# A change to a kernel

A Trainium2 kernel in raw Bass. Each change is traced through the code before it is run; then its result is given, and at the end why.

## The inputs

From the reference program:

~~~python
D_MODEL = 1024
BATCH = 1
SEQ = 512
DEPTH = 2
PLE_DIM = 256
N_EVEN = (DEPTH + 1) // 2
N_ODD = DEPTH // 2
A_WIDTH = D_MODEL // 2
A_GROUPS = 4
A_GROUP_DIM = A_WIDTH // A_GROUPS
A_CHUNK = 128
B_HEADS = 4
B_HEAD_DIM = (D_MODEL // 2) // B_HEADS
B_WIDTH = B_HEADS * B_HEAD_DIM
B_CONV = 4
B_CHUNK = 64
C_HEADS = 8
C_HEAD_DIM = D_MODEL // (2 * C_HEADS)
C_VALUE_DIM = 2 * C_HEAD_DIM
Q_BLOCK = 128
D_FF = 4 * D_MODEL
EVEN_IN = 2 * A_WIDTH + 4 * B_WIDTH + 2 * B_HEADS
NORM_EPS = 1e-6
RES_SCALE = 0.5
N_MIXERS = 2
N_GLA = (DEPTH + 1) // 2
N_NSA = DEPTH // 2
ROPE_THETA = 10000.0
NEG = -1e30
BIG = 1e9
GLA_HEADS = 4
GLA_DK = D_MODEL // 2 // GLA_HEADS
GLA_DV = D_MODEL // GLA_HEADS
GLA_QK = GLA_HEADS * GLA_DK
GLA_V = GLA_HEADS * GLA_DV
GLA_GATE_RANK = 16
GLA_GATE_NORMALIZER = 16.0
GLA_CHUNK = 64
GLA_IN = 2 * GLA_QK + GLA_V + GLA_GATE_RANK + GLA_V
NSA_HEADS = 16
NSA_GROUPS = 4
NSA_HPG = NSA_HEADS // NSA_GROUPS
NSA_DH = D_MODEL // NSA_HEADS
CMP_BLOCK = 32
def setup_inputs(seed=0):
    out = dict(first_inputs(seed))
    for name, value in second_inputs(seed + 1).items():
        if name != "x":
            out[name + "_2"] = value
    return out
def setup_inputs(seed=0):
    import zlib
    import numpy as np
    out = dict(_drawn_inputs(seed))
    spreads = {}
    factors = {'ln_ple': 3.231,
     'gla_b_gk_2': 8.0,
     'nsa_b_gate_2': 8.0,
     'nsa_pe_k_2': 52.506,
     'nsa_pe_v_2': 6.289}
    for name, (base, spread) in spreads.items():
        noise = np.random.default_rng([zlib.crc32(name.encode()), seed]).standard_normal(out[name].shape)
        drawn = base * np.exp(spread * noise) if base else spread * noise
        out[name] = __import__('jax').numpy.asarray(drawn.astype(out[name].dtype))
    for name, factor in factors.items():
        out[name] = (out[name] * factor).astype(out[name].dtype)
    return out
~~~

## The kernel

This version passes the check below. Parts that the changes do not touch are left out, as marked.

~~~python
import math
from contextlib import ExitStack
import numpy as np
import concourse.bass as bass
from concourse import mybir
F32 = mybir.dt.float32
# ... lines 7 to 12 stand in the diff
NEG = -1.0e30
# ... lines 14 to 20 left out
N_NM, N_P, N_DA, N_DB, N_N = 0, 512, 640, 896, 1152
N_CM, N_CN, N_BD, N_IR, N_INV, N_N2 = 0, 128, 256, 260, 264, 266
# ... lines 23 to 58 left out
    for par in range(2):
# ... lines 60 to 81 left out
    def T(w, c0, c1, k0=0, k1=8):
# ... lines 83 to 86 left out
        def up(q):
            F(I["w_mlp1"][i], 1024 * q, 1024 * q + 1024)
# ... lines 89 to 136 left out
    def wait_ge(self, *a, **k):
        return self
# ... lines 139 to 143 left out
        self.do, self.name, self.seen, self.made, self.table = do, name, {}, 0, "ln_exp"
    def wait_ge(self, sem, n):
        if sem is not None and self.seen.get(sem.name, 0) < n:
            self.seen[sem.name] = n
            self.do.wait_ge(sem, n)
class Book:
# ... lines 150 to 155 left out
    def put(self, event, name, n):
        assert not self.known or self.value[event] == (name, n), event
        assert self.known or event not in self.value, event
        self.value[event] = (name, n)
    def up(self, name, *event, by=1):
        self.n[name] = self.n.get(name, 0) + by
        if event:
            self.put(event, name, self.n[name])
        return self.sem(name), by
# ... lines 165 to 167 left out
    def at(self, *event):
        if not self.known:
            return None, 0
        name, n = self.value[event]
        return self.sem(name), n
# ... lines 173 to 176 left out
class Banks:
    def __init__(self, book):
        self.book, self.where = book, {}
# ... lines 180 to 189 stand in the diff
        if keep:
            self.kept.add(b)
        return b
    def drop(self, *job):
        self.kept.discard(self.where[job][0])
    def empty(self, *job):
        b, n = self.where[job]
        return self.book.sem(f"bank{b}_read"), n - 1
    def filled(self, *job):
        return self.book.sem(f"bank{self.where[job][0]}_full"), 1
    def full(self, *job):
        b, n = self.where.get(job, (0, 1))
        return self.book.sem(f"bank{b}_full"), n
    def read(self, *job):
        return self.book.sem(f"bank{self.where[job][0]}_read"), 1
    def free(self, *job):
# ... lines 206 to 211 stand in the diff
    out = [("rows", ("full", "columns"))]
    def norm(n):
        out.extend(((("nt", n, t, h), ("xl", n, t, h)) for t in range(4) for h in range(2)))
    def mlp(l):
        out.extend((("hid", l, q, m), ("hid_lo", l, q, m)) for q in range(4) for m in range(8))
# ... lines 217 to 225 stand in the diff
                    out.extend((("nt", n, u, h), ("xl", n, u, h)) for h in range(2))
# ... lines 227 to 258 left out
    before = None
    for kind, pair in (("kc", 0), ("kc", 1), ("vc", 0), ("vc", 1), ("ks", 0), ("ks", 1), ("kw", 0), ("kw", 1)):
        if before:
            rotated(*before)
        out.append((("rk", kind, pair), ("full", "rda" if kind == "vc" else "rdb", kind, pair, 1)))
# ... lines 264 to 275 stand in the diff
    with ExitStack() as ctx:
        def sb(name, shape, dt=F32):
            return ctx.enter_context(nc.sbuf_tensor(name, shape, dt))
        book = Book(lambda name: ctx.enter_context(nc.semaphore(name)))
        ps = Banks(book)
        up, at, now = book.up, book.at, book.now
        H = sb("H", [128, 4, 1024])
        XH = sb("XH", [128, 8, 512], FR)
        XL = sb("XL", [128, 8, 512], FR)
        NR, NS_ = 2, 3
        RAW = sb("RAW", [128, NR, 2048])
        WH = sb("WH", [128, NS_, 1024], FR)
        WL = sb("WL", [128, NS_, 1024], FR)
        CB = sb("CB", [128, C_N])
        CS = sb("CS", [128, 1152])
        XN = sb("XN", [128, 2, 1024])
        TM = sb("TM", [128, 4, 512])
        COL = sb("COL", [128, 158])
        ST = sb("ST", [128, 304])
        with nc.sbuf_tensor("AR", [128, 12, 2048], F32) as AR:
            pass
        with nc.sbuf_tensor("HP", [128, 2, 2, 8, 512], FR) as HP:
            pass
# ... lines 299 to 305 stand in the diff
        EPSC = CB[:, C_EPS:C_EPS + 1]
        LNQC = CB[:, C_LNQ:C_LNQ + 1]
# ... lines 308 to 312 left out
        def slot(i, n=1):
            return AR[:, i:i + n, :].rearrange("p a b -> p (a b)")
        def col(r, n=1):
            return COL[:, r:r + n]
        def b1(ap, n):
            return ap.unsqueeze(1).broadcast_to([ap.shape[0], n, ap.shape[1]])
        def b2(ap, n):
            return ap.unsqueeze(2).broadcast_to([ap.shape[0], ap.shape[1], n])
        def quad(ap):
            return ap.rearrange("p (h t) -> p h t", h=4)
        turn = turns()
        tm_at = {name: i for i, (name, _) in enumerate(turn)}
        def tm(*name):
            return TM[:, tm_at[name] % 4, :]
        def tm_clear(*name):
# ... lines 328 to 335 left out
        def bank(*job):
            return PS[ps.where[job][0]]
        def tt(x, o, a, b, op):
            return x.do.tensor_tensor(o, a, b, op)
        def ts(x, o, a, s1, s2, op0, op1=None):
            if op1 is None:
                return x.do.tensor_scalar(o, a, s1, None, op0)
            return x.do.tensor_scalar(o, a, s1, s2, op0, op1)
        def stt(x, o, a, s, b, op0, op1):
            return x.do.scalar_tensor_tensor(out=o, in0=a, scalar=s, in1=b, op0=op0, op1=op1)
        def act(a, o, i, func, **kw):
            if func in (ACT.Ln, ACT.Exp):
                if a.table != "ln_exp":
                    a.do.preload_act_table_set("natural_log_exp_and_others")
                a.table = "ln_exp"
            elif func not in (ACT.Square, ACT.Copy, ACT.Abs, ACT.Relu):
                a.table = func
            return a.do.activation(o, i, func, **kw)
        def step(x, instruction):
            instruction.then_inc(*up(x.name + "_step"))
            x.wait_ge(*now(x.name + "_step"))
# ... lines 357 to 360 left out
        for u, (kind, src) in enumerate(plan):
            n = {"F": 2, "T": 2, "P": 2, "V": 2, "S": 1}[kind]
            parts += [(u, i, n) for i in range(n)]
        first_part = {}
# ... lines 365 to 397 left out
        def dve_weights(v, upto):
            while v.made <= upto and v.made < len(parts):
                j = v.made
                r, hi, lo = part_views(j)
# ... lines 402 to 407 left out
        def part(p, kind):
            j = p.made
            assert plan[parts[j][0]][0] == kind, (j, kind)
            p.made += 1
            _, hi, lo = part_views(j)
            return j, hi, lo
        def three(xs, ws, n):
            for k in range(n):
                (ah, al), (bh, bl) = xs(k), ws(k)
                yield ah, bh
                yield ah, bl
                yield al, bh
        def chain(p, o, pairs, start=True, stop=True):
            pairs = list(pairs)
            for i, (l, r) in enumerate(pairs):
                m = p.do.matmul(o, l, r, start=start and i == 0, stop=stop and i == len(pairs) - 1)
            return m
        def several(p, job, items, keep=False):
            b = ps.take(*job, keep=keep)
            p.wait_ge(*ps.empty(*job))
            for o, l, r in items(PS[b]):
                m = p.do.matmul(o, l, r, start=True, stop=True)
            m.then_inc(*ps.filled(*job))
        def turned(p, job, items):
            b = ps.take(*job)
            p.wait_ge(*ps.empty(*job))
            for o, i in items(PS[b]):
                m = p.do.transpose(o, i, IDT[0:i.shape[0], 0:i.shape[0]])
# ... lines 436 to 441 stand in the diff
            j, hi, lo = part(p, kind)
            b = ps.take(*job, keep=keep)
            p.wait_ge(*at("w", j))
            p.wait_ge(*ps.empty(*job))
            chain(p, PS[b][0:hi.shape[2], :], three(lambda k: (hi[:, k, :], lo[:, k, :]), xs_feat, 8)).then_inc(
# ... lines 447 to 449 left out
        def feats_first(p, jobs, n, kinds="FFF"):
            got = [part(p, kind) for kind in kinds]
            bs = [ps.take(*job) for job in jobs]
            for half in range(2):
                c = slice(256 * half, 256 * half + 256)
                for t in (2 * half, 2 * half + 1):
                    p.wait_ge(*at("xl", n, t, 1))
                for (j, hi, lo), b, job in zip(got, bs, jobs):
                    p.wait_ge(*at("w", j))
                    p.wait_ge(*ps.empty(*job))
                    m = chain(p, PS[b][0:hi.shape[2], c],
                              three(lambda k: (hi[:, k, :], lo[:, k, :]), lambda k: xs_feat(k, c), 8))
                    if half:
# ... lines 463 to 479 stand in the diff
                    for i, (w, hi, lo) in enumerate(got):
                        kk, N = hi.shape[1], hi.shape[2]
                        done = j + i == n_parts - 1
                        if j + i == 0:
                            p.wait_ge(*ps.empty(*job))
                        p.wait_ge(*at("w", w))
                        ready(p, j + i, t)
                        m = chain(p, o[:, 0:N], three(lambda k: (xs[0][:, kk * (j + i) + k, c], xs[1][:, kk * (j + i) + k, c]),
                                                      lambda k: (hi[:, k, :], lo[:, k, :]), kk), j + i == 0, done)
# ... lines 489 to 499 stand in the diff
                j += n
        def normed(n):
            def ready(p, j, t):
                p.wait_ge(*at("xl", n, t, 1))
# ... lines 504 to 798 left out
        VB, KD, AT, QK, X, Y, M = nv(9), nv(10), nv(11), nv(1), nv(7), nv(8), nv(5)
# ... lines 800 to 1328 left out
        MXC = [ST[:, 16 + 8 * i:24 + 8 * i] for i in range(NB)]
# ... lines 1330 to 1359 left out
            def scores(u):
                h, q = o_units[u]
                nk = o_width(u)
                for r in range(2):
                    p.wait_ge(*ps.free("oq", 0, h))
                    p.wait_ge(*ps.free("oq", 1, h))
                    several(p, ("os", u, r), lambda b: [(b[:, 0:nk], OQ[64 * r:64 * r + 64, h, 128 * q:128 * q + 128],
                                                         OK[64 * r:64 * r + 64, h, 0:nk])])
# ... lines 1368 to 1584 left out
        def dve_out_add(v, i, t):
            Y, _ = out_slots(i)
# ... lines 1587 to 1595 left out
        CN = slot(11)[:, 1536:1536 + N_N2]
# ... lines 1597 to 1902 left out
        NM = CS[:, N_NM:N_NM + 512]
# ... lines 1904 to 1906 left out
        NQ = slot(0, 2).rearrange("p (m t) -> p m t", m=8)
        KS, KW = quad(slot(2)), quad(slot(3))
        VS = slot(4)[:, 0:1024].rearrange("p (t n) -> p t n", t=4)
        VW = slot(4)[:, 1024:2048].rearrange("p (t n) -> p t n", t=4)
        NZ = slot(5, 2).rearrange("p (m t) -> p m t", m=8)
# ... lines 1912 to 1914 left out
        KC = XN[:, 0, 0:128]
        VC = slot(11)[:, 512:1536].rearrange("p (g e d) -> p g e d", g=4, e=4)
        W2 = XN[:, 1, 0:256].rearrange("p (s k d) -> p s k d", s=2, k=2)
        HD = XN[:, 0, 256:768].rearrange("p (s k c) -> p s k c", s=2, k=2)
# ... lines 1919 to 1958 stand in the diff
            turned(p, ("few_t", "n"), lambda b: [
# ... lines 1960 to 1963 left out
            def rotate_q(m):
                p.wait_ge(*ps.free("nq", m))
                p.wait_ge(*at("c_nsa"))
# ... lines 1967 to 1989 left out
            for i, kind in enumerate(n_steps):
# ... lines 1991 to 1997 left out
                if not kind:
                    br = i // 7
                    toks(p, ("nvv", br), normed(NSA), 2, "V")
                    if br:
# ... lines 2002 to 2006 left out
                        chain(p, PS[b][:, 0:128], [(W2D[:, m, :, :].rearrange("p e d -> p (e d)"), HD[:, 0, m, :])
                                                   for m in range(2)]).then_inc(*ps.filled(*job))
# ... lines 2009 to 2011 left out
            p.wait_ge(*ps.empty("vcb"))
            p.wait_ge(*at("w2_v"))
            for g in range(4):
                p.wait_ge(*at("r4", g))
                r4 = tm("r4", g)[:, 0:256].rearrange("p (k e c) -> p k e c", k=2, e=4)
# ... lines 2017 to 2079 stand in the diff
            act(a, GT, GT, ACT.Sigmoid).then_inc(*up("n_gates", "n_gates"))
            for m in range(8):
                a.wait_ge(*ps.full("nq", m))
                a.wait_ge(*tm_clear("rq", m))
                act(a, tm("rq", m), bank("nq", m)[:, :], ACT.Copy, scale=64 ** -0.5).then_inc(*ps.read("nq", m))
# ... lines 2085 to 2098 left out
            for i, kind in enumerate(n_steps):
# ... lines 2100 to 2106 left out
                else:
                    br = i // 7
# ... lines 2109 to 2116 left out
            def z_gate(m):
                z = NZ[:, m, :]
                a.wait_ge(*ps.full("nz", m))
                a.wait_ge(*ps.full("cmp", 1, 1))
                step(a, act(a, z, bank("nz", m)[:, :], ACT.Exp, scale=-1.0))
                step(a, act(a, z, z, ACT.Ln, bias=ONEC))
# ... lines 2123 to 2164 stand in the diff
            dve_weights(v, first_part["ns",] + 2)
            v.wait_ge(*ps.full("ns"))
            v.wait_ge(*tm_clear("few", "n"))
# ... lines 2168 to 2171 left out
            tt(v, GT.rearrange("p (t n) -> p t n", t=4), bank("few_t", "n")[:, 0:192].rearrange("p (t n) -> p t n", t=4),
               b1(GB, 4), ALU.add).then_inc(*ps.read("few_t", "n"))
# ... lines 2174 to 2249 left out
                        v.do.tensor_copy(KC, bank("keys")[:, 0:128]).then_inc(*ps.read("keys"))
# ... lines 2251 to 2257 left out
            def z_gate(m):
                z = NZ[:, m, :]
                v.wait_ge(*at("nz_sig", m))
                tt(v, z, bank("nz", m)[:, :], z, ALU.mult).then_inc(*ps.read("nz", m))
                dve_weights(v, first_part["nz", m] + 3)
            z_gate(0)
            v.wait_ge(*ps.full("vcb"))
# ... lines 2265 to 2361 stand in the diff
            load(g, "pe_v", ("pe_v",), PE_R[16:32, :], I["nsa_pe_v_2"].rearrange("a (l r) d -> (a l) (r d)", r=2))
            load(g, "gate_bias", ("gate_bias",), GB, I["nsa_b_gate_2"][0].partition_broadcast(128))
            load(g, "w2_k", ("w2_k",), W2[:, 0, :, :], I["nsa_ck_w2_2"][0].rearrange("(k p) d -> p k d", p=128))
            load(g, "w2_v", ("w2_v",), W2[:, 1, :, :], I["nsa_cv_w2_2"][0].rearrange("(k p) d -> p k d", p=128))
# ... lines 2366 to 2372 stand in the diff
                    (R_O, 8, I["ln_mix_o"].rearrange("a (k p) -> (a k) p", p=128), 0, 128),
# ... lines 2374 to 2449 left out
        def sync_program(s):
            load(s, "c_base", ("c_base",), CB[:, :], K["c_base"])
# ... lines 2452 to 2461 stand in the diff
            program(Engine(Tally(), name))
# ... lines 2463 to 2494 left out
~~~

## The check

Each version is built for the chip and then run in the instruction-level simulator with its race detector on. The run must end, and the outputs must be finite and agree with the reference within bounds. A version can fail by a data race, a semaphore race, a deadlock, NaN or inf, wrong values, a read of memory that it has not written, or a refusal by the build. The simulator fills memory that was never written with NaN and refuses most reads of bytes that still belong to an earlier tile.

## Change 1, to the kernel above

~~~diff
--- before.py
+++ after.py
@@ -7,6 +7,7 @@
 I32 = mybir.dt.int32
 U32 = mybir.dt.uint32
 FR = mybir.dt.float32r
+BF = mybir.dt.bfloat16
 ALU = mybir.AluOpType
 ACT = mybir.ActivationFunctionType
 AX = mybir.AxisListType
@@ -180,10 +181,12 @@
         self.restart()
     def restart(self):
         self.next, self.fills, self.kept = 0, [0] * 8, set()
-    def take(self, *job, keep=False):
-        while self.next in self.kept:
-            self.next = (self.next + 1) % 8
-        b, self.next = self.next, (self.next + 1) % 8
+    def take(self, *job, keep=False, bank=None):
+        if bank is None:
+            while self.next in self.kept:
+                self.next = (self.next + 1) % 8
+            bank, self.next = self.next, (self.next + 1) % 8
+        b = bank
         self.fills[b] += 1
         assert self.where.get(job, (b, self.fills[b])) == (b, self.fills[b]), job
         self.where[job] = (b, self.fills[b])
@@ -206,6 +209,7 @@
         b, n = self.where.get(job, (0, 1))
         return self.book.sem(f"bank{b}_read"), n
 EVEN, MLP0, PLE0, ODD, MLP1, PLE1, GLA, NSA = range(8)
+TILES = (0, 1, 2, 3), (3, 2, 1, 0)
 def odd_feats():
     return [(j, m + i) for m in (0, 2, 4, 6) for j in range(2) for i in range(2)]
 def turns():
@@ -217,9 +221,9 @@
     def squared(i, c, t):
         out.append((("ysq", i, c, t), ("ysq", i, c, t)))
     def out_norm(i, n):
-        for t in range(4):
+        for t in TILES[i]:
             squared(i, 0, t)
-        for t in range(4):
+        for t in TILES[i]:
             squared(i, 1, t)
             if n is not None:
                 for u in ([t - 1] if t else []) + ([3] if t == 3 else []):
@@ -264,12 +268,7 @@
         before = kind, pair
     rotated(*before)
     out.extend((("r4", g), ("full", "vcb")) for g in range(4))
-    for i in range(132):
-        if i >= 3 and (i - 3) % 8 == 7:
-            out.append((("nv", i - 3), ("oo", i - 3)))
-        if i >= 36 and i % 32 == 5:
-            out.extend((("mix", (i - 37) // 32, f), ("mx", (i - 37) // 32, f)) for f in range(2))
-    out.extend((("mix", 3, f), ("mx", 3, f)) for f in range(2))
+    out.extend((("mix", q, f), ("mx", q, f)) for f in range(2) for q in (3, 2, 1, 0))
     out_norm(1, None)
     return out
 def bass_decoder_pair(nc, I, K, out):
@@ -299,7 +298,8 @@
         with nc.sbuf_tensor("PP0", [128, 20480], F32):
             with nc.sbuf_tensor("PP", [128, 2, 2, 512], FR) as PP:
                 pass
-        PS = [ctx.enter_context(nc.psum_tensor(f"PS{i}", [128, 512], F32)) for i in range(8)]
+        PSUM = ctx.enter_context(nc.psum_tensor("PSUM", [128, 8, 512], F32))
+        PS = [PSUM[:, i, :] for i in range(8)]
         IDT = CB[:, C_ID:C_ID + 128]
         ONE = CB[:, C_ONE:C_ONE + 128]
         UTR = CB[:, C_U:C_U + 128]
@@ -436,6 +436,22 @@
             m.then_inc(*ps.filled(*job))
         def xs_feat(k, c=slice(0, 512)):
             return XH[:, k, c], XL[:, k, c]
+        def feat_slowly(p, job, n, bank, count):
+            for t in range(4):
+                p.wait_ge(*at("xl", n, t, 1))
+            j, hi, lo = part(p, "F")
+            first_part[job] = j
+            ps.take(*job, bank=bank)
+            p.wait_ge(*at("w", j))
+            p.wait_ge(*ps.empty(*job))
+            pairs = list(three(lambda k: (hi[:, k, :], lo[:, k, :]), xs_feat, 8))
+            for i, (l, r) in enumerate(pairs):
+                if i and i % count == 0:
+                    yield
+                m = p.do.matmul(PS[bank], l, r, start=i == 0, stop=i == len(pairs) - 1)
+            m.then_inc(*ps.filled(*job))
+            book.put(("used", j), f"bank{bank}_full", ps.where[job][1])
+            yield
         def feat(p, job, n, kind="F", keep=False):
             for t in range(4):
                 p.wait_ge(*at("xl", n, t, 1))
@@ -463,17 +479,18 @@
                         m.then_inc(*ps.filled(*job))
                         book.put(("used", j), f"bank{b}_full", ps.where[job][1])
                         first_part[job] = j
-        def toks(p, tag, ready, n_parts=4, kind="T", xs=None, tail=False, head=False, mid=(), after=None):
+        def toks(p, tag, ready, n_parts=4, kind="T", xs=None, tail=False, head=False, mid=(), after=None,
+                 tiles=(0, 1, 2, 3), banks=(None,) * 4):
             xs, mid = xs or (XH, XL), list(mid)
             for t in range(4):
-                ps.take(*tag, t, keep=True)
+                ps.take(*tag, t, keep=True, bank=banks[t])
             j = 0
             while j < n_parts:
                 n = min(3, n_parts) if (head and j == 0) or (tail and j == n_parts - min(3, n_parts)) else 1
                 got = [part(p, kind) for _ in range(n)]
                 if j == 0:
                     first_part[tag] = got[0][0]
-                for t in range(4):
+                for t in tiles:
                     job = (*tag, t)
                     o = bank(*job)
                     c = slice(128 * t, 128 * t + 128)
@@ -489,11 +506,11 @@
                         if done:
                             m.then_inc(*ps.filled(*job))
                             ps.drop(*job)
-                            if t == 3:
+                            if t == tiles[3]:
                                 book.put(("used", w), f"bank{ps.where[job][0]}_full", ps.where[job][1])
-                        elif t == 3:
+                        elif t == tiles[3]:
                             m.then_inc(*up("w_used", "used", w))
-                    if mid and (n > 1 or t == 3):
+                    if mid and (n > 1 or t == tiles[3]):
                         mid.pop(0)()
                     if after and j + n == n_parts:
                         after(t)
@@ -1919,40 +1936,45 @@
         W2D = XN[:, 1, 256:512].rearrange("p (k e d) -> p k e d", k=2, e=2)
         F = slot(9).rearrange("p (l g c) -> p l g c", l=16, g=4)
         W1 = slot(5, 2).rearrange("p (l n) -> p l n", l=16)
-        OO = [slot(7)[:, 1024 * i:1024 * i + 1024] for i in range(2)]
-        NS = 4
-        NSB = [slot(8)[:, 512 * i:512 * i + 512] for i in range(NS)]
-        PT = [slot(9)[:, 512 * i:512 * i + 512].rearrange("p (c q) -> p c q", c=4) for i in range(4)]
-        PC = slot(11)[:, 0:512].rearrange("p (h c) -> p h c", h=16)
-        PCT = slot(10)[:, 0:512]
-        CMX, CRC = ST[:, 208:224], ST[:, 224:240]
-        MX = ST[:, 240:304].rearrange("p (c i) -> p c i", i=16)
-        n_units = [(q, br, h) for q in range(4) for br in range(2) for h in range(16)]
-        NU = len(n_units)
+        PT = [slot(9)[:, 1024 * i:1024 * i + 1024].rearrange("p (r n) -> p r n", r=2) for i in range(2)]
+        NSB = [slot(i // 2 + 7)[:, 1024 * (i % 2):1024 * (i % 2) + 1024].rearrange("p (r n) -> p r n", r=2) for i in range(3)]
+        PC = slot(11)[:, 0:256].rearrange("p (h c) -> p h c", h=8)
+        PCT = slot(10)[:, 0:256]
+        IDB = CS[:, 0:64].bitcast(BF)
+        NMB = CS[:, 64:128].bitcast(BF)
+        NEGM, SUMS, SHARE = ([ST[:, b + 8 * i:b + 8 * i + 8] for i in range(2)] for b in (208, 224, 240))
+        CMX, CRC = ST[:, 256:264], ST[:, 264:272]
+        ACC, MORE = 6, 7
+        BESIDE = (4, 2, 1, 1)
+        n_at = [(f, q, br, 4 * f + m) for f in range(2) for q in (3, 2, 1, 0)
+                for br, m in [(None, 0)] + [(b, m) for b in range(2) for m in range(0, 4, BESIDE[q])]]
+        NT = len(n_at)
+        ends = {i: x[:2] for i, x in enumerate(n_at) if i == NT - 1 or n_at[i + 1][:2] != x[:2]}
+        splits = {31: (0, 3), 32: (0, 2), 33: (0, 1), 34: (0, 0)}
+        splits.update({i + 2: x for i, x in ends.items() if x[0]})
         n_steps = [("kc", 0), ("kc", 1), ("vc", 0), ("vc", 1), ("ks", 0), ("ks", 1), None, ("kw", 0), ("kw", 1), None]
         pieces = {2: (0, 0), 3: (0, 1), 4: (0, 2), 7: (1, 0), 8: (1, 1), 9: (1, 2)}
-        def n_width(u):
-            return 128 * (n_units[u][0] + 1)
         def gates(q):
             return GT[:, 48 * q:48 * q + 48].rearrange("p (h e) -> p h e", e=3)
         def value_gather(x, g):
             x.wait_ge(*ps.free("rda", "vc", g // 2, g % 2))
-        def nsa_round(i, scores, masked, exps, turn_, values, z_gate, z_feat, compressed, mixed):
-            for stage, u in ((scores, i + 2), (masked, i + 1), (exps, i), (turn_, i - 1), (values, i - 3)):
-                if stage and 0 <= u < NU:
-                    stage(u)
-            if z_gate and 1 <= i < 8:
-                z_gate(i)
-            if z_feat and 0 <= i < 7:
-                z_feat(i + 1)
-            if compressed and 0 <= i < 8 and i % 2 == 0 and compressed[i // 2]:
-                compressed[i // 2](0)
-            if compressed and 16 <= i % 32 < 24 and i % 2 == 0 and 0 <= i < 96 and compressed[(i % 32 - 16) // 2]:
-                compressed[(i % 32 - 16) // 2](i // 32 + 1)
-            if mixed and i >= 36 and i % 32 == 5:
-                mixed((i - 5) // 32 - 1)
+        def nsa_step(i, stages):
+            for stage, ahead in stages:
+                if 0 <= i + ahead < NT:
+                    stage(i + ahead)
+        def view(u):
+            f, q, br, m = n_at[u]
+            n, nk = BESIDE[q], 128 * (q + 1)
+            b = 2 * (u % 2)
+            return PSUM[:, b:b + 2, 0:n * nk].rearrange("p r (m k) -> p r m k", m=n)
+        def shares(u):
+            f, q, br, m = n_at[u]
+            n, nk = BESIDE[q], 128 * (q + 1)
+            return NSB[u % 3][:, :, 0:n * nk].rearrange("p r (m k) -> p r m k", m=n)
+        def few_heads(ap, n):
+            return ap[:, 0:2 * n].rearrange("p (r m) -> p r m", r=2)
         def mixed_ready(p, j, t):
-            p.wait_ge(*at("mx", t, 1))
+            p.wait_ge(*at("mx", t, j // 2))
         def pe_nsa(p):
             feats_first(p, [("ns",), ("nq", 0), ("nq", 1)], NSA, "SFF")
             p.wait_ge(*ps.free("ns"))
@@ -2017,63 +2039,100 @@
                 m = chain(p, PS[b][:, 64 * g:64 * g + 64], [(r4[:, m, :, :].rearrange("p e c -> p (e c)"), W2[:, 1, m, :])
                                                             for m in range(2)])
             m.then_inc(*ps.filled("vcb"))
-            def logits_c(q):
-                p.wait_ge(*ps.free("keys"))
+            def scores(u):
+                f, q, br, m0 = n_at[u]
+                n, nk = BESIDE[q], 128 * (q + 1)
+                cs = slice(128 * q, 128 * q + 128)
                 p.wait_ge(*at("q", 7))
-                for par in range(2):
-                    several(p, ("lc", q, par), lambda b: [
-                        (b[:, 32 * j:32 * j + 32], NQ[64 * par:64 * par + 64, j, 128 * q:128 * q + 128],
-                         KC[64 * par:64 * par + 64, 32 * (j // 2):32 * (j // 2) + 32]) for j in range(8)])
-            def turn_c(q):
-                p.wait_ge(*at("pc", q))
-                turned(p, ("pct", q), lambda b: [
-                    (b[:, 128 * g:128 * g + 128], PC[:, 4 * g:4 * g + 4, :].rearrange("p h c -> p (h c)")) for g in range(4)])
-            def values_c(q):
-                p.wait_ge(*ps.free("pct", q))
-                p.wait_ge(*ps.free("vcb"))
-                for f in range(2):
-                    several(p, ("vcq", q, f), lambda b: [
-                        (b[:, 256 * j:256 * j + 256], PCT[:, 128 * (2 * f + j):128 * (2 * f + j) + 128],
-                         VC[:, 2 * f + j, :, :].rearrange("p e d -> p (e d)")) for j in range(2)])
-            def scores(u):
-                q, br, h = n_units[u]
-                nk = n_width(u)
-                p0 = 64 * (h % 2)
-                p.wait_ge(*at("q", 7))
-                p.wait_ge(*at("kv", "kw", 3))
-                several(p, ("sc", u), lambda b: [(b[:, 0:nk], NQ[p0:p0 + 64, h // 2, 128 * q:128 * q + 128],
-                                                  (KS, KW)[br][p0:p0 + 64, h // 4, 0:nk])])
+                for r in range(2):
+                    ps.take("sc", u, r, bank=2 * (u % 2) + r)
+                    p.wait_ge(*ps.empty("sc", u, r))
+                o = [bank("sc", u, r) for r in range(2)]
+                if br is None:
+                    p.wait_ge(*ps.free("keys"))
+                    for j in range(4):
+                        for r in range(2):
+                            h = slice(64 * r, 64 * r + 64)
+                            x = p.do.matmul(o[r][:, 32 * j:32 * j + 32], NQ[h, m0 + j, cs],
+                                            KC[h, 32 * ((m0 + j) // 2):32 * ((m0 + j) // 2) + 32], start=True, stop=True)
+                            if j == 3:
+                                x.then_inc(*ps.filled("sc", u, r))
+                    return
+                p.wait_ge(*at("kv", "kw" if br else "ks", 3))
+                p.wait_ge(*at("mask"))
+                for j in range(n):
+                    for r in range(2):
+                        h = slice(64 * r, 64 * r + 64)
+                        p.do.matmul(o[r][:, nk * j:nk * j + nk], NQ[h, m0 + j, cs], (KS, KW)[br][h, (m0 + j) // 2, 0:nk],
+                                    start=j == 0, stop=False, skip_group_check=True)
+                for r in range(2):
+                    p.do.matmul(o[r][:, 0:n * nk].rearrange("p (m k) -> p m k", m=n)[:, :, nk - 128:nk], IDB, b1(NMB, n),
+                                start=False, stop=True, skip_group_check=True).then_inc(*ps.filled("sc", u, r))
             def turn_(u):
-                p.wait_ge(*at("n_exp", u))
-                several(p, ("pt", u), lambda b: [(b[:, 128 * c:128 * c + 128], NSB[u % NS][:, 128 * c:128 * c + 128], IDT)
-                                                 for c in range(n_units[u][0] + 1)])
+                f, q, br, m0 = n_at[u]
+                n, nk = BESIDE[q], 128 * (q + 1)
+                p.wait_ge(*at("share", u))
+                for r in range(2 if br is not None else 1):
+                    job = ("pb", u, r)
+                    o = PS[ps.take(*job, bank=4 + r)]
+                    p.wait_ge(*ps.empty(*job))
+                    if br is None:
+                        for g in range(2):
+                            x = p.do.transpose(o[:, 128 * g:128 * g + 128],
+                                               PC[:, 4 * g:4 * g + 4, :].rearrange("p h c -> p (h c)"), IDT)
+                    else:
+                        for c in range(q + 1):
+                            for j in range(n):
+                                x = p.do.transpose(o[:, 128 * (c * n + j):128 * (c * n + j) + 128],
+                                                   NSB[u % 3][:, r, nk * j + 128 * c:nk * j + 128 * c + 128], IDT)
+                    x.then_inc(*ps.filled(*job))
             def values(u):
-                q, br, h = n_units[u]
-                job = ("nv", u - h % 8)
-                if h % 8 == 0:
-                    ps.take(*job, keep=True)
+                f, q, br, m0 = n_at[u]
+                n = BESIDE[q]
+                job = ("acc", f, q)
+                if br is None:
+                    o = PS[ps.take(*job, bank=ACC)]
                     p.wait_ge(*ps.empty(*job))
-                p.wait_ge(*ps.free("pt", u))
-                p.wait_ge(*ps.free("nvv", 1, 3))
-                m = chain(p, bank(*job)[:, 64 * (h % 8):64 * (h % 8) + 64],
-                          [(PT[u % 4][:, c, :], (VS, VW)[br][:, c, 64 * (h // 4):64 * (h // 4) + 64]) for c in range(q + 1)])
-                if h % 8 == 7:
-                    m.then_inc(*ps.filled(*job))
-                    book.put(("pt_used", u), f"bank{ps.where[job][0]}_full", ps.where[job][1])
-                    ps.drop(*job)
+                    p.wait_ge(*ps.free("pb", u, 0))
+                    p.wait_ge(*ps.free("vcb"))
+                    for j in range(4):
+                        x = p.do.matmul(o[:, 128 * j:128 * j + 128],
+                                        VC[:, (m0 + j) // 2, 2 * (j % 2):2 * (j % 2) + 2, :].rearrange("p e d -> p (e d)"),
+                                        PCT[:, 128 * (j // 2):128 * (j // 2) + 128], start=j == 0, stop=False,
+                                        skip_group_check=True)
                 else:
-                    m.then_inc(*up("pt_used", "pt_used", u))
-            def mixed(q):
-                p.wait_ge(*at("oo", 32 * q + 31))
-                for f in range(2):
-                    turned(p, ("mt", q, f), lambda b: [
-                        (b[:, 128 * c:128 * c + 128], OO[q % 2][:, 512 * f + 128 * c:512 * f + 128 * c + 128])
-                        for c in range(4)])
-            for i in range(-2, NU + 4):
-                nsa_round(i, scores, None, None, turn_, values, None, lambda m: feat(p, ("nz", m), NSA),
-                          (logits_c, None, turn_c, values_c), mixed)
-            toks(p, ("yo", 1, 0), mixed_ready, head=True, mid=[lambda: mixed(3)])
-            toks(p, ("yo", 1, 1), mixed_ready, tail=True)
+                    o = bank(*job)
+                    for r in range(2):
+                        p.wait_ge(*ps.free("pb", u, r))
+                    p.wait_ge(*ps.free("nvv", br, 3))
+                    for c in range(q + 1):
+                        for j in range(0, n, 2):
+                            w = min(n, 2)
+                            g, l = (m0 + j) // 2, m0 + j - 4 * f
+                            for r in range(2):
+                                x = p.do.matmul(o[64 * r:64 * r + 64, 128 * l:128 * (l + w)], (VS, VW)[br][:, c, 64 * g:64 * g + 64],
+                                                PT[u % 2][:, r, 128 * (c * n + j):128 * (c * n + j + w)], start=False,
+                                                stop=u in ends and c == q, skip_group_check=True)
+                if u in ends:
+                    x.then_inc(*ps.filled(*job))
+                    book.put(("pt_used", u), f"bank{ACC}_full", ps.where[job][1])
+                else:
+                    x.then_inc(*up("pt_used", "pt_used", u))
+            def more():
+                for m in range(2, 8):
+                    yield from feat_slowly(p, ("nz", m), NSA, MORE, 5)
+            rest = more()
+            def step_(i):
+                nsa_step(i, ((scores, 2), (turn_, 0), (values, -1)))
+                if 0 <= i < 30:
+                    next(rest)
+            step_(-2)
+            feat(p, ("nz", 1), NSA)
+            for i in range(-1, NT - 2):
+                step_(i)
+            toks(p, ("yo", 1, 0), mixed_ready, head=True, mid=[lambda: step_(NT - 2), lambda: step_(NT - 1), lambda: step_(NT)],
+                 tiles=TILES[1], banks=(0, 1, 2, 3))
+            toks(p, ("yo", 1, 1), mixed_ready, tail=True, tiles=TILES[1], banks=(4, 5, 6, 7))
         def act_nsa(a):
             act_weights(a, first_part["ns",] + 5)
             a.wait_ge(*ps.free("few_t", "n"))
@@ -2123,42 +2182,54 @@
                 act(a, z, z, ACT.Exp, scale=-1.0).then_inc(*up("nz_sig", "nz_sig", m))
                 act_weights(a, first_part["nz", m] + 3)
             z_gate(0)
-            def logits_c(q):
-                a.wait_ge(*at("pc_less", q))
-                act(a, PC, PC, ACT.Exp).then_inc(*up("pc_exp", "pc_exp", q))
-            def turn_c(q):
-                if q:
-                    a.wait_ge(*ps.full("vcq", q - 1, 1))
-                a.wait_ge(*ps.full("pct", q))
-                a.do.copy(PCT, bank("pct", q)[:, :]).then_inc(*ps.read("pct", q))
             def exps(u):
-                x = NSB[u % NS][:, 0:n_width(u)]
-                a.wait_ge(*at("n_masked", u))
-                act(a, x, x, ACT.Exp, bias=MX[:, 1, u % 16:u % 16 + 1], accum_out=MX[:, 2, u % 16:u % 16 + 1]).then_inc(
-                    *up("n_exp", "n_exp", u))
+                f, q, br, m0 = n_at[u]
+                a.wait_ge(*at("negmax", u))
+                if br is None:
+                    act(a, PC, PC, ACT.Exp).then_inc(*up("n_exp", "n_exp", u))
+                    return
+                if u >= 3:
+                    a.wait_ge(*ps.full("pb", u - 3, 1 if n_at[u - 3][2] is not None else 0))
+                n = BESIDE[q]
+                for r in range(2):
+                    for j in range(n):
+                        x = act(a, shares(u)[:, r, j, :], view(u)[:, r, j, :], ACT.Exp, bias=NEGM[u % 2][:, r * n + j:r * n + j + 1],
+                                accum_out=SUMS[u % 2][:, r * n + j:r * n + j + 1])
+                    x.then_inc(*ps.read("sc", u, r))
             def turn_(u):
-                if u % 2:
-                    q = n_units[u][0]
-                    if u >= 4:
-                        a.wait_ge(*at("pt_used", u - 4))
-                    a.wait_ge(*ps.full("pt", u))
-                    a.do.copy(PT[u % 4][:, 0:q + 1, :],
-                              bank("pt", u)[:, 0:128 * (q + 1)].rearrange("p (c n) -> p c n", n=128)).then_inc(*ps.read("pt", u))
-            def mixed(q):
-                for f in range(2):
-                    a.wait_ge(*ps.free("mt", q, f))
-                    a.do.copy(XH[:, 4 * f:4 * f + 4, 128 * q:128 * q + 128], quad(tm("mix", q, f))).then_inc(
-                        *up("mx_hi", "mx_hi", q, f))
-            for i in range(-2, NU + 4):
-                nsa_round(i, None, None, exps, turn_, None, z_gate, None, (logits_c, None, turn_c, None), mixed)
+                f, q, br, m0 = n_at[u]
+                a.wait_ge(*ps.full("pb", u, 0))
+                if br is None:
+                    if u:
+                        a.wait_ge(*at("pt_used", max(x for x in range(u) if n_at[x][2] is None)))
+                    a.do.copy(PCT, bank("pb", u, 0)[:, 0:256]).then_inc(*ps.read("pb", u, 0))
+                    return
+                if u >= 2:
+                    a.wait_ge(*at("pt_used", u - 2))
+                w = 128 * BESIDE[q] * (q + 1)
+                a.do.copy(PT[u % 2][:, 0, 0:w], bank("pb", u, 0)[:, 0:w]).then_inc(*ps.read("pb", u, 0))
+            def split_(f, q):
+                a.wait_ge(*at("mixed", q, f))
+                a.wait_ge(*ps.full("nz", 7))
+                a.do.copy(XH[:, 4 * f:4 * f + 4, 128 * q:128 * q + 128], quad(tm("mix", q, f))).then_inc(
+                    *up("mx_hi", "mx_hi", q, f))
+            def step_(i):
+                if i in splits:
+                    split_(*splits[i])
+                if 0 < i <= 30 and i % 5 == 0:
+                    z_gate(1 + i // 5)
+                nsa_step(i, ((turn_, 0), (exps, 2)))
+            step_(-2)
+            z_gate(1)
+            for i in range(-1, NT + 2):
+                step_(i)
             j = first_part["yo", 1, 0]
-            mixed(3)
             act_weights(a, j + 5)
-            for t in range(4):
+            for t in TILES[1]:
                 act_out_square(a, 1, 0, t)
             act_weights(a, j + 6)
             act_weights(a, first_part["yo", 1, 1] + 3)
-            for t in range(4):
+            for t in TILES[1]:
                 act_out_square(a, 1, 1, t)
                 act_out_scale(a, 1, t)
         def dve_nsa(v):
@@ -2265,97 +2336,99 @@
             for g in range(4):
                 m = tt(v, VC[:, g, :, :], b1(bank("vcb")[:, 64 * g:64 * g + 64], 4), b2(CN[:, N_BD:N_BD + 4], 64), ALU.mult)
             m.then_inc(*ps.read("vcb"))
-            def logits_c(q):
-                if q:
-                    v.wait_ge(*ps.full("pct", q - 1))
-                for par in range(2):
-                    v.wait_ge(*ps.full("lc", q, par))
-                    tt(v, PC[:, par:16:2, :], bank("lc", q, par)[:, 0:256].rearrange("p (h c) -> p h c", h=8),
-                       b1(CN[:, N_CN + 32 * q:N_CN + 32 * q + 32], 8), ALU.add).then_inc(*ps.read("lc", q, par))
-                v.wait_ge(*ps.free("lc", q, 0))
-                v.wait_ge(*ps.free("lc", q, 1))
+            def most(u):
+                f, q, br, m0 = n_at[u]
+                for r in range(2):
+                    v.wait_ge(*ps.full("sc", u, r))
+                if br is not None:
+                    v.do.tensor_reduce(few_heads(NEGM[u % 2], BESIDE[q]), view(u), AX.X, ALU.max, negate=True).then_inc(
+                        *up("negmax", "negmax", u))
+                    return
+                if u:
+                    v.wait_ge(*ps.full("pb", max(x for x in range(u) if n_at[x][2] is None), 0))
+                for r in range(2):
+                    tt(v, PC[:, r:8:2, :], bank("sc", u, r)[:, 0:128].rearrange("p (h c) -> p h c", h=4),
+                       b1(CN[:, N_CN + 32 * q:N_CN + 32 * q + 32], 4), ALU.add).then_inc(*ps.read("sc", u, r))
+                for r in range(2):
+                    v.wait_ge(*ps.free("sc", u, r))
                 step(v, v.do.tensor_reduce(CMX, PC, AX.X, ALU.max))
-                tt(v, PC, PC, b2(CMX, 32), ALU.subtract).then_inc(*up("pc_less", "pc_less", q))
-            def sums_c(q):
-                v.wait_ge(*at("pc_exp", q))
-                tt(v, PC, PC, b1(CN[:, N_CM + 32 * q:N_CM + 32 * q + 32], 16), ALU.mult).then_inc(*up("pc", "pc", q))
-                v.wait_ge(*at("pc", q))
-                step(v, v.do.tensor_reduce(CMX, PC, AX.X, ALU.add))
-                step(v, ts(v, CMX, CMX, CN[:, N_IR + q:N_IR + q + 1], None, ALU.add))
-                step(v, v.do.reciprocal(CRC, CMX))
+                tt(v, PC, PC, b2(CMX, 32), ALU.subtract).then_inc(*up("negmax", "negmax", u))
+            def scale(u):
+                f, q, br, m0 = n_at[u]
+                n = BESIDE[q]
                 v.wait_ge(*at("n_gates"))
-                tt(v, CRC, CRC, gates(q)[:, :, 0], ALU.mult).then_inc(*up("c_scale", "c_scale", q))
-            def values_c(q):
-                v.wait_ge(*at("c_scale", q))
-                if q >= 2:
-                    v.wait_ge(*ps.full("mt", q - 2, 1))
-                for f in range(2):
-                    v.wait_ge(*ps.full("vcq", q, f))
-                    tt(v, OO[q % 2][:, 512 * f:512 * f + 512].rearrange("p (h d) -> p h d", h=8),
-                       bank("vcq", q, f)[:, :].rearrange("p (h d) -> p h d", h=8), b2(CRC[:, 8 * f:8 * f + 8], 64),
-                       ALU.mult).then_inc(*ps.read("vcq", q, f))
-            def masked(u):
-                nk = n_width(u)
-                x, mx, ng = NSB[u % NS][:, 0:nk], MX[:, 0, u % 16:u % 16 + 1], MX[:, 1, u % 16:u % 16 + 1]
-                if u >= NS:
-                    v.wait_ge(*ps.full("pt", u - NS))
-                v.wait_ge(*ps.full("sc", u))
-                v.do.tensor_tensor_reduce(out=x, in0=bank("sc", u)[:, 0:nk], in1=NM[:, 512 - nk:512], scale=1.0,
-                                          scalar=-3.0e38, op0=ALU.add, op1=ALU.max, accum_out=mx).then_inc(*ps.read("sc", u))
-                v.wait_ge(*ps.free("sc", u))
-                ts(v, ng, mx, -1.0, None, ALU.mult).then_inc(*up("n_masked", "n_masked", u))
+                if br is None:
+                    v.wait_ge(*at("n_exp", u))
+                    step(v, tt(v, PC, PC, b1(CN[:, N_CM + 32 * q:N_CM + 32 * q + 32], 8), ALU.mult))
+                    step(v, v.do.tensor_reduce(CMX, PC, AX.X, ALU.add))
+                    step(v, ts(v, CMX, CMX, CN[:, N_IR + q:N_IR + q + 1], None, ALU.add))
+                    if u:
+                        v.wait_ge(*at("share", max(x for x in range(u) if n_at[x][2] is None)))
+                    step(v, v.do.reciprocal(CRC, CMX))
+                    tt(v, CRC, CRC, gates(q)[:, 8 * f:8 * f + 8, 0], ALU.mult).then_inc(*up("n_scale", "n_scale", u))
+                    return
+                for r in range(2):
+                    v.wait_ge(*ps.free("sc", u, r))
+                if u >= 2:
+                    v.wait_ge(*at("share", u - 2))
+                x = few_heads(SHARE[u % 2], n)
+                step(v, v.do.reciprocal(x, few_heads(SUMS[u % 2], n)))
+                tt(v, x, x, gates(q)[:, 2 * m0:2 * m0 + 2 * n, 1 + br].rearrange("p (m r) -> p r m", r=2), ALU.mult).then_inc(
+                    *up("n_scale", "n_scale", u))
             def turn_(u):
-                if u % 2 == 0:
-                    q = n_units[u][0]
-                    if u >= 4:
-                        v.wait_ge(*at("pt_used", u - 4))
-                    v.wait_ge(*ps.full("pt", u))
-                    v.do.tensor_copy(PT[u % 4][:, 0:q + 1, :],
-                                     bank("pt", u)[:, 0:128 * (q + 1)].rearrange("p (c n) -> p c n", n=128)).then_inc(
-                        *ps.read("pt", u))
-            def values(u):
-                q, br, h = n_units[u]
-                if h % 8 != 7:
-                    return
-                f, g0 = h // 8, u - 7
-                sm, rc = MX[:, 2, 8 * f:8 * f + 8], MX[:, 3, 8 * f:8 * f + 8]
-                x = tm("nv", u)
-                v.wait_ge(*ps.full("nv", g0))
-                step(v, v.do.reciprocal(rc, sm))
-                step(v, tt(v, rc, rc, gates(q)[:, 8 * f:8 * f + 8, 1 + br], ALU.mult))
-                v.wait_ge(*tm_clear("nv", u))
-                tt(v, x.rearrange("p (h d) -> p h d", h=8), bank("nv", g0)[:, :].rearrange("p (h d) -> p h d", h=8),
-                   b2(rc, 64), ALU.mult).then_inc(*ps.read("nv", g0))
-                v.wait_ge(*ps.free("nv", g0))
-                v.wait_ge(*ps.free("vcq", q, f))
-                if br:
-                    v.wait_ge(*at("oo", u - 16))
-                o = OO[q % 2][:, 512 * f:512 * f + 512]
-                tt(v, o, o, x, ALU.add).then_inc(*up("oo", "oo", u))
-            def mixed(q):
-                for f in range(2):
-                    v.wait_ge(*ps.full("mt", q, f))
-                    v.wait_ge(*ps.free("nz", 7))
+                f, q, br, m0 = n_at[u]
+                if br is not None:
+                    if u >= 2:
+                        v.wait_ge(*at("pt_used", u - 2))
+                    v.wait_ge(*ps.full("pb", u, 1))
+                    w = 128 * BESIDE[q] * (q + 1)
+                    v.do.tensor_copy(PT[u % 2][:, 1, 0:w], bank("pb", u, 1)[:, 0:w]).then_inc(*ps.read("pb", u, 1))
+            def mix(u):
+                if u in ends:
+                    f, q = ends[u]
+                    v.wait_ge(*ps.full("acc", f, q))
+                    v.wait_ge(*ps.free("nz", 4 * f + 3))
                     v.wait_ge(*tm_clear("mix", q, f))
-                    tt(v, quad(tm("mix", q, f)), quad(bank("mt", q, f)[:, :]), NZ[:, 4 * f:4 * f + 4, 128 * q:128 * q + 128],
-                       ALU.mult).then_inc(*ps.read("mt", q, f))
-                    v.wait_ge(*at("mx_hi", q, f))
-                    c = slice(128 * q, 128 * q + 128)
-                    tt(v, XL[:, 4 * f:4 * f + 4, c], quad(tm("mix", q, f)), XH[:, 4 * f:4 * f + 4, c].bitcast(F32),
-                       ALU.subtract).then_inc(*up("mx", "mx", q, f))
-            for i in range(-2, NU + 4):
-                nsa_round(i, None, masked, None, turn_, values, z_gate, None, (logits_c, sums_c, None, values_c), mixed)
+                    tt(v, quad(tm("mix", q, f)), quad(bank("acc", f, q)), NZ[:, 4 * f:4 * f + 4, 128 * q:128 * q + 128],
+                       ALU.mult).then_inc(*ps.read("acc", f, q))
+                    book.put(("mixed", q, f), f"bank{ACC}_read", ps.where["acc", f, q][1])
+            def split_(f, q):
+                v.wait_ge(*at("mx_hi", q, f))
+                c = slice(128 * q, 128 * q + 128)
+                tt(v, XL[:, 4 * f:4 * f + 4, c], quad(tm("mix", q, f)), XH[:, 4 * f:4 * f + 4, c].bitcast(F32),
+                   ALU.subtract).then_inc(*up("mx", "mx", q, f))
+            def step_(i):
+                nsa_step(i, ((most, 2), (scale, 1), (turn_, 0), (mix, -1)))
+                if i in splits:
+                    split_(*splits[i])
+                if 0 < i <= 30 and i % 5 == 0:
+                    z_gate(1 + i // 5)
+            v.wait_ge(*at("c_nsa"))
+            v.do.tensor_copy(IDB, IDT)
+            v.do.tensor_copy(NMB, NM[:, 384:512]).then_inc(*up("mask", "mask"))
+            step_(-2)
+            z_gate(1)
+            for i in range(-1, NT + 2):
+                step_(i)
             j = first_part["yo", 1, 0]
-            mixed(3)
             dve_weights(v, j + 5)
-            for t in range(4):
+            for t in TILES[1]:
                 dve_out_gain(v, 1, 0, t)
             dve_weights(v, j + 6)
             dve_weights(v, first_part["yo", 1, 1] + 3)
-            for t in range(4):
+            for t in TILES[1]:
                 dve_out_gain(v, 1, 1, t)
                 dve_out_add(v, 1, t)
         def pool_nsa(g):
+            def share(u):
+                g.wait_ge(*at("n_scale", u))
+                f, q, br, m0 = n_at[u]
+                if br is None:
+                    x = tt(g, PC, PC, b2(CRC, 32), ALU.mult)
+                else:
+                    n, nk = BESIDE[q], 128 * (q + 1)
+                    x = tt(g, shares(u), shares(u), few_heads(SHARE[u % 2], n).unsqueeze(3).broadcast_to([128, 2, n, nk]), ALU.mult)
+                x.then_inc(*up("share", "share", u))
             g.wait_ge(*at("xl", NSA, 3, 1))
             load(g, "c_nsa", ("c_nsa",), CS[:, 0:N_N], K["c_nsa"])
             load(g, "pe_k", ("pe_k",), PE_R[0:16, :], I["nsa_pe_k_2"].rearrange("a (l r) d -> (a l) (r d)", r=2))
@@ -2366,7 +2439,9 @@
             load(g, "w1", ("w1", 0), W1, I["nsa_ck_w1_2"][0].rearrange("(l p) n -> p l n", p=128))
             g.wait_ge(*ps.full("cmp", 0, 1))
             load(g, "w1", ("w1", 1), W1, I["nsa_cv_w1_2"][0].rearrange("(l p) n -> p l n", p=128))
-            g.wait_ge(*ps.full("sc", NU - 1))
+            for i in range(-1, NT):
+                nsa_step(i, ((share, 1),))
+            g.wait_ge(*ps.full("sc", NT - 1, 1))
             load(g, "post_gain1", ("post_gain", 1), out_slots(1)[1], I["post_norm_2"][1].partition_broadcast(128))
         def gain_rows():
             return [(R_E, 8, I["ln_mix_e"].rearrange("a (k p) -> (a k) p", p=128), 0, 128),
@@ -2452,10 +2527,10 @@
             sync_weights(s, 0, 2)
             load_rows(s, False)
             sync_weights(s, 2, len(plan))
-            for t in range(4):
+            for t in TILES[1]:
                 s.wait_ge(*at("h_res", 1, t))
                 load(s, "stored", ("stored", t), out[0, 128 * t:128 * t + 128, :], H[:, t, :])
-            s.wait_ge(*at("stored", 3))
+            s.wait_ge(*at("stored", 0))
         programs = [("tensor", pe_program), ("scalar", act_program), ("vector", dve_program), ("pool", pool_program),
                     ("sync", sync_program)]
         for name, program in programs:
~~~

### Trace

1. Hunks in order.
- `BF` is added.
- `Banks.take` gains `bank=`, which leaves `self.next` alone.
- `TILES` reverses the tile order for the second half. `turns` reorders the TM entries: "nv" goes, and "mix" runs f outer, q 3..0.
- One `PSUM` tensor `[128,8,512]` replaces eight, and `PS[i]` is a view of it.
- `feat_slowly` makes one feature projection in pieces. `toks` gains `tiles` and `banks`.
- NSA tables: `PT`, `NSB`, `PC`, `PCT`, bf16 `IDB`/`NMB` inside CS, `NEGM`/`SUMS`/`SHARE` in ST, `n_at`, `ends`, `splits`.
- PE: scores on banks 0-3, transposes on 4-5, ACC on 6, nz 2..7 on 7.
- ACT: `exps` from PSUM, `turn_`, `split_`, z gates every fifth step.
- DVE: `most`, `scale`, `turn_`, `mix`, `split_`, z gates every fifth step. Pool: `share`. Sync: stores reversed.

2. Sizes of `n_at`. `BESIDE = (4, 2, 1, 1)`. For q=3: one compressed entry plus 2·4 = 9. For q=2: 9. For q=1: 1+2·2 = 5. For q=0: 1+2·1 = 3. That is 26 per f, so NT = 52. `ends` is keyed 8, 17, 22, 25, 34, 43, 48, 51, with `ends[8] = (0,3)`. `splits` has 31..34 for f=0 and 36, 45, 50, 53 for f=1. The last trip is i = NT+1 = 53, so every split is reached.

3. Score bank width: n·nk is 512, 384, 512, 512 for q = 3, 2, 1, 0, so each r fits one bank. Does the mask matmul accumulate correctly? The j=0 matmul has `start=True`, which clears the bits of the whole bank on all four quadrants (the Trainium skill's PSUM page). Later j write fresh columns with clear bits, so they overwrite. The mask matmul finds set bits on its last 128 columns and adds `IDB.T @ NMB` = NMB. Sound.

4. IDB and NMB bytes: CS columns 0:64 and 64:128. The source `NM[:, 384:512]` does not overlap them. DVE waits `at("c_nsa")` before writing, and PE waits `at("mask")` before reading. Two bf16 operands are legal for PE.

5. Reuse of score banks. `scores(u)` waits `ps.empty("sc", u, r)`. The read increment comes from DVE for a compressed unit and from ACT's `exps` otherwise. Can PE refill while DVE still reduces? ACT first waits `at("negmax", u)`, so the ACT increment also covers the DVE read. One increment per fill, so the counts agree.

6. NEGM and SUMS have two copies. `most(u)` rewrites `NEGM[u % 2]`, read by `exps(u-2)`. In the previous step `scale(u-2)` waited `ps.free("sc", u-2, r)`. `exps(u)` rewrites SUMS after `negmax(u)`, which DVE issues after the stepped reciprocal of `scale(u-2)`. NSB: `exps(u)` waits the full of `("pb", u-3, 1)`, the last PE read of that copy. `SHARE` waits `at("share", u-2)`. `PT` waits `pt_used` of u-2. These close.

7. `feat_slowly`: 24 matmuls (8·3), `count` 5. It yields before i = 5, 10, 15, 20 and once at the end, so five `next` calls per projection. Six projections take 30 calls, for PE steps i = 0..29. Thus nz 2 ends in step 4, nz 3 in step 9, nz 4 in step 14, nz 7 in step 29. The order of `part(p, "F")` stays nz 1, then 2..7.

8. Bank 7 hand-over. nz 3 begins in PE step 5 and waits for the read of nz 2. DVE gives that in `z_gate(1 + 5 // 5)` = `z_gate(2)` at the end of its step 5. Before it come `most(7)`, `scale(6)`, `turn_(5)`, `mix(4)`. PE issues `scores(7)` and `turn_(5)` earlier in its own step 5; 4 is not in `ends`. No cycle here.

9. Now DVE step 9, the first with an end. `(mix, -1)` calls `mix(8)`; `ends[8] = (0,3)`. It waits `ps.full("acc", 0, 3)`, raised by `values(8)` in PE step 9. That is reachable.

10. The next line is `v.wait_ge(*ps.free("nz", 4 * f + 3))` with f=0: `free("nz", 3)`. `free` returns `bank7_read` with the fill count of nz 3, one above that of nz 2. Who raises it? Only DVE's `z_gate(3)`, by `.then_inc(*ps.read("nz", m))`. When does that run? `if 0 < i <= 30 and i % 5 == 0: z_gate(1 + i // 5)` gives m=3 at i=10. In step 9 DVE has issued only m = 0, 1, 2.

11. Could another increment meet the count? Bank 7's next fill after nz 2 is nz 3: scores, transposes and ACC take banks 0-6 explicitly, and the automatic `take` for nz 1 came before nz 2. PE cannot start nz 4 on bank 7 before nz 3 is read. Could `seen` skip the wait? It skips only counts already waited for, and no earlier DVE wait names nz 3's read. So DVE waits in step 9 for its own instruction of step 10, whatever the other engines do.

12. Remaining places, briefly. `mix(17)` at step 18 wants the same nz 3. For f=1, `mix(34)` at step 35 wants nz 7, read at step 30, so that side is ordered. PV outputs on partitions `64*r` with `stop` only at an end accumulate onto the compressed product opened by `start=j == 0`. The Pool multiply works on SBUF with three free dims. No earlier failure appears in steps -2 to 8 of the printed lines.

13. Weighing: the wait of step 10 is certain on every schedule. DVE blocks before `z_gate(3)`; PE then blocks on bank 7 for nz 4 or on later scores, and ACT and Pool follow. The forecast is a deadlock of DVE on `bank7_read` at `mix(8)`.

Verdict before the run: it deadlocks (chance of passing: 4 in 100).

### Result

The version deadlocked.

~~~text
DeadlockException: Deadlock detected!
simulate(): machine quiescent with 38 timeline(s) still parked — deadlock:
  core 0 I-13440: parked on SemWait { wait: SyncWait { sync_type: semaphore, id: 206, ant_name: Some("negmax"), wait_mode: sem_ge_imm, wait_value: Some(13), wait_reg: None }, receive_overhead_ns: 8 }
  core 0 I-17062: parked on SemWait { wait: SyncWait { sync_type: semaphore, id: 114, ant_name: Some("bank7_read"), wait_mode: sem_ge_imm, wait_value: Some(90), wait_reg: None }, receive_overhead_ns: 7 }
  core 0 I-17792: parked on SemWait { wait: SyncWait { sync_type: semaphore, id: 207, ant_name: Some("n_scale"), wait_mode: sem_ge_imm, wait_value: Some(12), wait_reg: None }, receive_overhead_ns: 35 }
[cut]
~~~

## Trying a fix

Steps 9 to 11 find it: DVE parks in `mix(8)` on `bank7_read` 90, before its own `z_gate(3)`. `negmax` 13 and `n_scale` 12 fit `exps(12)` on ACT and `share(11)` on Pool, both waiting for DVE's step 10. The message is cut.

~~~diff
--- before.py
+++ after.py
@@ -2399,9 +2399,10 @@
                    ALU.subtract).then_inc(*up("mx", "mx", q, f))
             def step_(i):
-                nsa_step(i, ((most, 2), (scale, 1), (turn_, 0), (mix, -1)))
+                nsa_step(i, ((most, 2), (scale, 1), (turn_, 0)))
+                if 0 < i < 30 and i % 5 == 4:
+                    z_gate(2 + i // 5)
+                nsa_step(i, ((mix, -1),))
                 if i in splits:
                     split_(*splits[i])
-                if 0 < i <= 30 and i % 5 == 0:
-                    z_gate(1 + i // 5)
             v.wait_ge(*at("c_nsa"))
             v.do.tensor_copy(IDB, IDT)
~~~

DVE now reads nz 3 in step 9, after `turn_(9)` and before `mix(8)`. PE fills it in that step, needing nothing later from DVE; ACT reaches its gate after `exps(11)`, whose `negmax` is already issued. Gates 2 to 7 still run once, in order, at steps 4 to 29. The risk is weight preparation inside the left-out helpers, or a later race, space clash or wrong value that the deadlock hid. Chance of passing: 71 in 100.

The patched version passed the check.

The pass confirms that running `z_gate(3)` before `mix(8)` removes the deadlock, in the simulator; the patched version was not run on a chip. The patch cures the fault and keeps the reordered pipeline. All six gates move a step earlier, though only gate 3 had to. The left-out lines hide the fills of bank 7 before nz 2, so it is likely, not shown, that 90 is the count of nz 3; `negmax` 13 and `n_scale` 12 place DVE between `scale(10)` and `most(12)`, where the printed code waits for `bank7_read` only in `mix(8)`.

## Why change 1 failed

A wait must not stand ahead of its only increment on one in-order queue. That follows from the code, and the Trainium skill's PSUM page calls the VectorE queue strict FIFO, so a chip would hang too (not run). In the kernel before the change the gates ran at i = 1 to 7, and the first `mixed` at i = 37.

The trace in hindsight. The forecast was right, and for the real cause. Step 10 decided it, with steps 7 and 9 giving the calls and the step number; step 11 excluded another increment.

Step 13 is false in "PE then blocks on bank 7 for nz 4 or on later scores". In its step 10 the tensor queue reaches `values(9)`, a compressed unit, whose `ps.empty` needs the bank 6 read that `mix(8)` should give. This precedes `next(rest)`, so nz 4 is not begun.

The patched version leaves the sizes and accumulation checked in steps 3 to 6 and 12 as they were, and its pass supports them, in the simulator only.

To carry over. When work is spread over steps of a software pipeline, compute for each wait the step in which it is issued and the step that issues its increment; if both are on one in-order queue, the increment must come first, the first group end included.
